# A change to a kernel

A Trainium2 kernel in raw Bass. Each change is traced through the code before it is run; then its result is given, and at the end why.

## The inputs

From the reference program:

~~~python
D_MODEL = 1024
BATCH = 1
SEQ = 1024
DEPTH = 2
LRU_WIDTH = D_MODEL
LRU_HEADS = 8
LRU_HEAD_DIM = LRU_WIDTH // LRU_HEADS
LRU_CONV = 4
LRU_C = 8.0
SC_WIDTH = D_MODEL
SC_HEADS = 8
SC_CONV = 3
POOL_WIDTH = 2 * D_MODEL
POOL_WINDOWS = (2, 4, 8, 16)
POOL_GROUPS = len(POOL_WINDOWS)
POOL_GROUP_DIM = POOL_WIDTH // POOL_GROUPS
EVEN_IN = 2 * LRU_WIDTH + 4 * SC_WIDTH
EVEN_SPLITS = (LRU_WIDTH, 2 * LRU_WIDTH, 2 * LRU_WIDTH + SC_WIDTH,
               2 * LRU_WIDTH + 2 * SC_WIDTH, 2 * LRU_WIDTH + 3 * SC_WIDTH)
N_EVEN = (DEPTH + 1) // 2
N_ODD = DEPTH // 2
EPS = 1e-6
kernel_name = "hybrid_rglru_shortconv_pool_adaln"
_drawn_inputs = setup_inputs
def setup_inputs(seed: int = 0) -> dict:
    key = jax.random.key(seed)
    ks = jax.random.split(key, 21)
    f32 = jnp.float32
    nrm = lambda k, shape, s: jax.random.normal(k, shape, f32) * s
    d = D_MODEL
    u = jax.random.uniform(ks[12], (N_EVEN, LRU_WIDTH), f32, minval=0.9, maxval=0.999)
    return {
        "x": nrm(ks[0], (BATCH, SEQ, d), 1.0),
        "c": nrm(ks[1], (BATCH, d), 1.0),
        "norm_g": 1.0 + nrm(ks[2], (DEPTH, d), 0.05),
        "mod_w": nrm(ks[3], (DEPTH, d, 3 * d), 0.5 * d ** -0.5),
        "mod_b": nrm(ks[4], (DEPTH, 3 * d), 0.02),
        "hy_w_in": nrm(ks[5], (N_EVEN, d, EVEN_IN), d ** -0.5),
        "hy_conv_w": nrm(ks[6], (N_EVEN, LRU_CONV, LRU_WIDTH), LRU_CONV ** -0.5),
        "hy_conv_b": nrm(ks[7], (N_EVEN, LRU_WIDTH), 0.02),
        "lru_w_a": nrm(ks[8], (N_EVEN, LRU_HEADS, LRU_HEAD_DIM, LRU_HEAD_DIM), LRU_HEAD_DIM ** -0.5),
        "lru_b_a": nrm(ks[9], (N_EVEN, LRU_WIDTH), 0.02),
        "lru_w_x": nrm(ks[10], (N_EVEN, LRU_HEADS, LRU_HEAD_DIM, LRU_HEAD_DIM), LRU_HEAD_DIM ** -0.5),
        "lru_b_x": nrm(ks[11], (N_EVEN, LRU_WIDTH), 0.02),
        "lru_lambda": jnp.log(u) - jnp.log1p(-u),
        "sc_conv_w": nrm(ks[13], (N_EVEN, SC_CONV, SC_WIDTH), SC_CONV ** -0.5),
        "hy_w_out": nrm(ks[14], (N_EVEN, LRU_WIDTH + SC_WIDTH, d), (LRU_WIDTH + SC_WIDTH) ** -0.5),
        "pool_w_in": nrm(ks[15], (N_ODD, d, 2 * POOL_WIDTH), d ** -0.5),
        "pool_w_grp": nrm(ks[16], (N_ODD, POOL_GROUPS, POOL_GROUP_DIM, POOL_GROUP_DIM), POOL_GROUP_DIM ** -0.5),
        "pool_b_grp": nrm(ks[17], (N_ODD, POOL_WIDTH), 0.02),
        "pool_scale": 1.0 + nrm(ks[18], (N_ODD, POOL_WIDTH), 0.1),
        "pool_w_out": nrm(ks[19], (N_ODD, POOL_WIDTH, d), POOL_WIDTH ** -0.5),
        "final_g": 1.0 + nrm(ks[20], (d,), 0.05),
    }
def setup_inputs(seed=0):
    import zlib
    import numpy as np
    out = dict(_drawn_inputs(seed))
    spreads = {}
    factors = {'hy_conv_b': 7.742,
     'lru_b_a': 64.0,
     'lru_b_x': 44.723,
     'pool_b_grp': 8.0,
     'pool_scale': 2.941}
    for name, (base, spread) in spreads.items():
        noise = np.random.default_rng([zlib.crc32(name.encode()), seed]).standard_normal(out[name].shape)
        drawn = base * np.exp(spread * noise) if base else spread * noise
        out[name] = __import__('jax').numpy.asarray(drawn.astype(out[name].dtype))
    for name, factor in factors.items():
        out[name] = (out[name] * factor).astype(out[name].dtype)
    return out
~~~

## The kernel

This version passes the check below. Parts that the changes do not touch are left out, as marked.

~~~python
from contextlib import ExitStack
import concourse.bass as bass
from concourse import mybir
F32 = mybir.dt.float32
F32R = mybir.dt.float32r
ALU = mybir.AluOpType
ACT = mybir.ActivationFunctionType
P = 128
SLOTS = 4
RAW = 2
HALF = 512
EPS = 1e-6
LRU_C = 8.0
TINY = 2.0 ** -110
WINDOWS = (2, 4, 8, 16)
PAD = max(WINDOWS)
ROWS_A = (("norm_g", 16), ("mod_b", 48), ("conv_w", 32), ("conv_b", 8), ("b_a", 8), ("b_x", 8), ("lam", 8))
ROWS_B = (("sc_w", 24), ("pool_b", 16), ("pool_scale", 16), ("final_g", 8))
COL = {}
for _name, _n in ROWS_A + ROWS_B:
    COL[_name] = sum(COL[k][1] for k in COL), _n
COL = {k: v[0] for k, v in COL.items()}
NCOL = sum(n for _, n in ROWS_A + ROWS_B)
L0_FIRST = ["xa", "gc", "v", "r", "i", "GM", "ga", "gbp", "gb"]
L0_NEXT = ["xa", "O0", "O1", "gc", "O2", "O3", "v", "O4", "O5", "r", "i", "O6", "O7", "ga", "gbp", "gb"]
L0_UNITS = ["v", "G", "ga", "M0", "gbp", "M1", "WoA", "WoB", "gb", "M2", "xa'", "gc'"]
L0_SPLITS = [u for u in L0_UNITS if u[0] != "M"]
L0_COLS = {"xa": 0, "ga": 1, "gbp": 2, "gc": 3, "v": 4, "gb": 5}
L1_FIRST = ["V0", "V1", "V2", "V3", "G0", "G1", "M0", "M1", "G2", "O0", "O1", "O2", "O3", "G3", "O4", "O5", "O6", "O7",
            "M2", "M3"]
L1_NEXT = ["V0", "Q0", "Q1", "V1", "Q2", "Q3", "V2", "Q4", "Q5", "V3", "Q6", "Q7"] + L1_FIRST[4:]
L1_LAST = L1_NEXT[:-6] + ["M2", "M3", "O4", "O5", "O6", "O7"]
L1_UNITS = ["V2", "V3", "G0", "G1", "WoA", "WoB", "M01", "G2", "G3", "M23", "WoC", "WoD", "V0'", "V1'"]
class Job:
    def __init__(self, const, turn=0, stride=0):
        self.const, self.turn, self.stride = const, turn, stride
        self.slot = const % SLOTS
        assert stride % SLOTS == 0
    @property
    def full(self):
        return self.turn * self.stride + (self.const + 1)
    @property
    def read(self):
        return self.turn * (self.stride // SLOTS) + (self.const // SLOTS + 1)
    @property
    def free(self):
        return None if self.const < SLOTS and self.stride == 0 else self.turn * (self.stride // SLOTS) + self.const // SLOTS
def build(nc, x, c, norm_g, mod_w, mod_b, hy_w_in, hy_conv_w, hy_conv_b, lru_w_a, lru_b_a, lru_w_x, lru_b_x,
          lru_lambda, sc_conv_w, hy_w_out, pool_w_in, pool_w_grp, pool_b_grp, pool_scale, pool_w_out, final_g, out):
    S, D = x.shape[1:]
    KB = D // P
    SB = S // P
    NH = S // HALF
    HEADS = lru_w_a.shape[1]
    GROUPS = len(WINDOWS)
    GB = pool_w_grp.shape[2] // P
    NMOD = 3 * D
    assert S == D == 1024 and KB == HEADS == 8 and GB == 4 and lru_w_a.shape[2] == P
    J_C, J_XT = 0, 1
    J_VEC = J_XT + SB
# ... lines 61 to 73 left out
    J_OUT = J_STAT2 + 1
    def l0_job(name, i, first):
        return Job(J_L0 + L0_FIRST.index(name)) if first else Job(J_L0N + L0_NEXT.index(name), i - 1, len(L0_NEXT))
    def l1_job(name, g, first, last):
        order = L1_LAST if last else L1_NEXT
        return Job(J_L1 + L1_FIRST.index(name)) if first else Job(J_L1N + order.index(name), g - 1, len(order))
    def l0_unit(name, i):
        at = 2 + L0_UNITS.index(name)
        return (at % RAW, i * (16 * len(L0_UNITS) // RAW) + 16 * (at // RAW + 1),
                i * len(L0_SPLITS) + (3 + L0_SPLITS.index(name) if name[0] != "M" else 0), i * len(L0_UNITS) + (at + 1))
    U_L1 = 2 + HEADS * len(L0_UNITS)
    N_L1 = 2 + HEADS * len(L0_SPLITS)
    def l1_unit(name, g):
        at = U_L1 + L1_UNITS.index(name)
        return (at % RAW, g * (16 * len(L1_UNITS) // RAW) + 16 * (at // RAW + 1),
                g * len(L1_UNITS) + (N_L1 + 1 + L1_UNITS.index(name)), g * len(L1_UNITS) + (at + 1))
    with ExitStack() as ctx:
        def sb(name, shape, dt=F32, stack=ctx):
            return stack.enter_context(nc.sbuf_tensor(name, shape, dt))
        def sem(name):
            return ctx.enter_context(nc.semaphore(name))
# ... lines 95 to 97 left out
        w_hi = sb("w_hi", [P, 2, 1024], F32R)
        w_lo = sb("w_lo", [P, 2, 1024], F32R)
# ... lines 100 to 103 left out
        y_hi = sb("y_hi", [P, 2, S], F32R)
# ... lines 105 to 141 left out
        XC, GCS, Z, SC, R, G, TH, A, A2, SGA, SGB = (scr[:, n, :] for n in range(11))
# ... lines 143 to 145 left out
        psum = ctx.enter_context(nc.psum_tensor("psum", [P, SLOTS, 1024], F32))
# ... lines 147 to 154 left out
        psum_full = sem("psum_full")
        evacuated = [sem(f"evacuated{n}") for n in range(SLOTS)]
# ... lines 157 to 191 left out
        gx_done = sem("gx_done")
        th_ready = sem("th_ready")
        a_ready = sem("a_ready")
        a2_ready = sem("a2_ready")
        m2_done = sem("m2_done")
        m_ready = sem("m_ready")
        m_reset = sem("m_reset")
        u_done = sem("u_done")
        scan_done = sem("scan_done")
        sga_ready = sem("sga_ready")
        sgb_ready = sem("sgb_ready")
        y_ready = sem("y_ready")
        yhi_ready = sem("yhi_ready")
        ylo_ready = sem("ylo_ready")
        win_step = sem("win_step")
        d_ready = sem("d_ready")
        dhi_ready = sem("dhi_ready")
        dlo_ready = sem("dlo_ready")
        sg_ready = sem("sg_ready")
        pads = sem("pads")
        def pair_operands(last):
            return (w_hi, w_lo, h_hi, h_lo) if last else (wo_hi, wo_lo, y_hi, y_lo)
        def v(name, n=0, count=1):
            return vec[:, bass.ds(COL[name] + n, count)]
        DIRECT = 5
        def stage_done(unit):
            if unit == DIRECT:
                return stage_summed, 1
            return stage_used, unit + 2 if unit < DIRECT else unit + 1
        block = ctx.enter_context(nc.Block())
        @block.sync
        def _(sp):
# ... lines 224 to 227 left out
            def parameter_rows(name, src):
                n = dict(ROWS_A + ROWS_B)[name]
                dst = rows_a[COL[name]:COL[name] + n, :] if COL[name] < P else rows_b[COL[name] - P:COL[name] - P + n, :]
                outer = " ".join("abc"[:len(src.shape) - 1])
                sp.dma_start(dst, src.rearrange(f"{outer} (r q) -> ({outer} r) q", q=P)).then_inc(rows_in, 16)
# ... lines 233 to 236 left out
            def stage_load(unit):
                part, k = unit // KB, unit % KB
                if unit >= 4:
                    sp.wait_ge(*stage_done(unit - 4))
                rows = mod_w[0][k * P:(k + 1) * P, :]
                if part < 2:
                    src = rows[:, 0:2 * D].rearrange("p (c n) -> p c n", c=2)[:, :, part * HALF:(part + 1) * HALF]
                else:
                    src = rows[:, 2 * D:3 * D].rearrange("p (c n) -> p c n", c=2)
                sp.dma_start(stage[:, unit % 4, :].rearrange("p (c n) -> p c n", c=2), src)\
                  .then_inc(stage_in[unit % 4], 16)
            def raw_load(at, src, blocks):
                sp.dma_start(raw[:, at, :].rearrange("p (k n) -> p k n", k=blocks), src).then_inc(raw_in[at], 16)
            hy_in = hy_w_in[0].rearrange("(k p) n -> p k n", p=P)
            pool_in = pool_w_in[0].rearrange("(k p) n -> p k n", p=P)
            def l0_loads(i, last, names=L0_UNITS):
                for name in names:
                    at, _, _, done = l0_unit(name, i)
# ... lines 255 to 309 left out
            for b in range(SB):
                j = Job(J_OUT + b)
                sp.wait_ge(evacuated[j.slot], j.read)
                sp.dma_start(out[0, b * P:(b + 1) * P, :], ob[:, b, :]).then_inc(out_done, 16)
            sp.wait_ge(out_done, 16 * SB)
        HALVES = [slice(hh * HALF, (hh + 1) * HALF) for hh in range(NH)]
        def h_count(turn, k, hh=NH - 1):
            return turn * KB + k + 1 + sum(first < (turn, k) for first in FIRST_H) + (hh if (turn, k) in FIRST_H else 0)
        FIRST_H = {(0, 0): diag0, (0, KB // 2): x_rows[:, 0, :], (1, 0): scr[:, 8, :]}
        LAM_STEPS = 3
        CONSTS = 6
        @block.gpsimd
        def _(pool):
# ... lines 323 to 332 left out
            for b in range(SB):
                nc.gpsimd.tensor_scalar(diag0[:, b * P:(b + 1) * P], ident[:, :], rstd[:, 0, b:b + 1], None, ALU.mult)\
                  .then_inc(diag0_ready, 1)
            pool.wait_ge(evacuated[Job(J_BC0).slot], Job(J_BC0).read)
            for k in range(KB):
                nc.gpsimd.tensor_tensor(x_rows[:, k, :], xT[:, k, :], bc_sb, ALU.mult).then_inc(xn_ready, 1)
# ... lines 339 to 341 left out
        def _(act):
            def split_hi(dst, unit, n=1024, second=None):
                slot, landed, _, _ = unit
                act.wait_ge(raw_in[slot], landed)
                if second is not None:
                    act.wait_ge(gate_x_in, second)
                nc.scalar.activation(dst, raw[:, slot, 0:n], ACT.Copy).then_inc(hi_done, 1)
            hx_count = [0]
            def load_root():
                nc.scalar.activation(spare[:, :], cst[:, 0:1], ACT.Sqrt).then_inc(root_loaded, 1)
            def squares(k, turn, sq):
                if k >= 2:
                    act.wait_ge(ssq_added, (turn - 1) * (KB - 2) + k - 1)
                nc.scalar.activation(sq[k % 2], xT[:, k, :], ACT.Square).then_inc(sq_ready, 1)
            def last_square(turn, job, sq):
                act.wait_ge(ssq_added, turn * (KB - 2))
                for cols, written, value, done in ((HALVES[0], x_half, turn, sq_half),
                                                   (HALVES[1], evacuated[job.slot], job.read, sq_ready)):
                    act.wait_ge(written, value)
                    nc.scalar.activation(sq[1][:, cols], xT[:, KB - 1, cols], ACT.Square).then_inc(done, 1)
            def root(turn, job):
                act.wait_ge(psum_full, job.full)
                nc.scalar.activation(sd[:, turn, :], psum[:, job.slot, 0:SB], ACT.Sqrt, scale=1.0 / D,
                                     bias=cst[:, 0:1]).then_inc(sd_ready, 1)
            def modulate(turn, hx):
                for k in range(KB):
# ... lines 368 to 379 left out
                    if turn and k == KB - 1:
                        act.wait_ge(evacuated[Job(J_BC1).slot], Job(J_BC1).read)
                    else:
                        act.wait_ge(xn_ready, turn * KB + k + 1)
# ... lines 384 to 386 left out
                    act.wait_ge(hx_ready, hx_count[0])
                    nc.scalar.activation(h_hi[:, k, :], hx[k % len(hx)], ACT.Copy).then_inc(hhi_ready, 1)
            act.wait_ge(evacuated[Job(J_C).slot], Job(J_C).read)
            nc.scalar.activation(ca[:, :], c_col[:, :], ACT.Sigmoid).then_inc(ca_sig, 1)
            act.wait_ge(const_step, CONSTS)
# ... lines 392 to 399 left out
            nc.scalar.activation(sd[:, 0, :], ss[:, :], ACT.Sqrt, scale=1.0 / D, bias=cst[:, 0:1]).then_inc(sd_ready, 1)
            split_hi(w_hi[:, 0, :], (0, 16, None, None))
            act.wait_ge(small, LAM_STEPS)
            nc.scalar.activation(sps[:, 1, :], sps[:, 0, :], ACT.Exp).then_inc(lam_exp, 1)
            j = Job(J_BC0)
            act.wait_ge(psum_full, j.full)
            for b in range(SB - SLOTS, SB):
                act.wait_ge(evacuated[Job(J_XT + b).slot], Job(J_XT + b).read)
            nc.scalar.activation(bc_sb, psum[:, j.slot, :], ACT.Copy).then_inc(evacuated[j.slot], 1)
            split_hi(w_hi[:, 1, :], (1, 16, None, None))
            modulate(0, [x_rows[:, k, :] for k in range(KB)])
            def l0(i, first):
                def job(name):
                    return l0_job(name, i, first)
                def output_rows(m):
                    split_hi(wo_hi[:, m, :], l0_unit(("WoA", "WoB")[m], i))
                act.wait_ge(psum_full, job("xa").full)
                split_hi(w_hi[:, 0, :], l0_unit("v", i))
                if not first:
                    act.wait_ge(gx_done, i)
                nc.scalar.activation(XC, psum[:, job("xa").slot, :], ACT.Identity, scale=v("conv_w", 3 * HEADS + i),
                                     bias=v("conv_b", i)).then_inc(conv0, 1)
                split_hi(g_hi[:, :], l0_unit("G", i), 2 * P, 16 * (i + 1))
                act.wait_ge(evacuated[job("xa").slot], job("xa").read)
                nc.scalar.activation(xc_hi[:, :], XC, ACT.Copy).then_inc(xc_hi_ready, 1)
                act.wait_ge(psum_full, job("gc").full)
                split_hi(w_hi[:, 1, :], l0_unit("ga", i))
                nc.scalar.activation(GCS, psum[:, job("gc").slot, :], ACT.Copy).then_inc(evacuated[job("gc").slot], 1)
                act.wait_ge(psum_full, job("v").full)
                split_hi(w_hi[:, 0, :], l0_unit("gbp", i))
                act.wait_ge(evacuated[job("v").slot], job("v").read)
                if not first:
                    act.wait_ge(y_ready, 2 * i)
                nc.scalar.activation(SC, Z, ACT.Copy, scale=v("sc_w", 2 * HEADS + i)).then_inc(sc0, 1)
                act.wait_ge(psum_full, job("r").full)
                nc.scalar.activation(R, psum[:, job("r").slot, :], ACT.Sigmoid, bias=v("b_a", i))\
                  .then_inc(evacuated[job("r").slot], 1)
                act.wait_ge(psum_full, job("i").full)
                nc.scalar.activation(G, psum[:, job("i").slot, :], ACT.Sigmoid, bias=v("b_x", i))\
                  .then_inc(evacuated[job("i").slot], 1)
                act.wait_ge(evacuated[job("r").slot], job("r").read)
                if first:
                    output_rows(0)
                    act.wait_ge(softplus_ready, 1)
                nc.scalar.activation(TH, R, ACT.Tanh, scale=c8[:, 0, bass.ds(i, 1)]).then_inc(th_ready, 1)
                nc.scalar.activation(A, R, ACT.Exp, scale=c8[:, 1, bass.ds(i, 1)]).then_inc(a_ready, 1)
                act.wait_ge(a_ready, i + 1)
                nc.scalar.activation(A2, A, ACT.Square).then_inc(a2_ready, 1)
                if first:
                    output_rows(1)
                act.wait_ge(m2_done, i + 1)
                nc.scalar.activation(A2, TH, ACT.Sqrt, bias=cst[:, 1:2]).then_inc(m_ready, 1)
                if not first:
                    act.wait_ge(psum_full, job("O7").full)
                    output_rows(0)
                    output_rows(1)
                act.wait_ge(psum_full, job("ga").full)
                split_hi(w_hi[:, 1, :], l0_unit("gb", i))
                nc.scalar.activation(SGA, psum[:, job("ga").slot, :], ACT.Sigmoid).then_inc(sga_ready, 1)
                act.wait_ge(psum_full, job("gbp").full)
                split_hi(w_hi[:, 0, :], l0_unit("xa'", i))
                act.wait_ge(y_ready, 2 * i + 1)
                nc.scalar.activation(y_hi[:, 0, :], SGA, ACT.Copy).then_inc(yhi_ready, 1)
                act.wait_ge(psum_full, job("gb").full)
                nc.scalar.activation(SGB, psum[:, job("gb").slot, :], ACT.Sigmoid).then_inc(sgb_ready, 1)
                split_hi(w_hi[:, 1, :], l0_unit("gc'", i))
                act.wait_ge(y_ready, 2 * i + 2)
                nc.scalar.activation(y_hi[:, 1, :], SGB, ACT.Copy).then_inc(yhi_ready, 1)
            l0(0, True)
            with act.Fori(1, HEADS) as i:
                l0(i, False)
            act.wait_ge(root_loaded, 1)
            load_root()
            sq = (scr[:, 0, :], scr[:, 1, :])
            for k in range(KB - 1):
                act.wait_ge(evacuated[Job(J_L0O + k).slot], Job(J_L0O + k).read)
                squares(k, 1, sq)
            last_square(1, Job(J_L0O + KB - 1), sq)
            root(1, Job(J_STAT1))
            act.wait_ge(modv_ready, 3)
            modulate(1, [scr[:, 4 + n, :] for n in range(4)])
            def l1(g, first, last):
                def job(name):
                    return l1_job(name, g, first, last)
                def unit(name):
                    return l1_unit(name, g)
                def pair_y(n):
                    for m in range(2):
                        j = job(f"M{n + m}")
                        act.wait_ge(evacuated[j.slot], j.read)
                        nc.scalar.activation((y_hi if n == 0 else pair_operands(last)[2])[:, m, :], sg[:, m, :],
                                             ACT.Copy).then_inc(yhi_ready, 1)
                def gates(n):
                    j = job(f"G{n}")
                    act.wait_ge(ylo_ready, GB * g + (2 * HEADS + n - 1))
                    nc.scalar.activation(sg[:, n % 2, :], psum[:, j.slot, :], ACT.Sigmoid).then_inc(sg_ready, 1)
                for n in range(GB):
# ... lines 497 to 499 left out
                    if n or not first:
                        act.wait_ge(dlo_ready, GB * g + n)
                    nc.scalar.activation(vp[:, PAD:], psum[:, j.slot, :], ACT.Copy).then_inc(evacuated[j.slot], 1)
                    act.wait_ge(d_ready, GB * g + (n + 1))
                    nc.scalar.activation(d_hi[:, n, :], vp[:, PAD:], ACT.Copy).then_inc(dhi_ready, 1)
                if not first:
                    act.wait_ge(psum_full, job("Q7").full)
# ... lines 507 to 513 left out
                gates(1)
                act.wait_ge(psum_full, job("M1").full)
                split_hi(w_hi[:, 0, :], unit("G3"))
                pair_y(0)
# ... lines 518 to 526 left out
                else:
                    act.wait_ge(psum_full, job("O7").full)
                    split_hi(wo_hi[:, 0, :], unit("WoC"))
                    split_hi(wo_hi[:, 1, :], unit("WoD"))
# ... lines 531 to 542 left out
            for k in range(KB):
                if k < KB - 1:
                    act.wait_ge(evacuated[Job(J_L1O + k).slot], Job(J_L1O + k).read)
                    squares(k, 2, sq)
                else:
                    last_square(2, Job(J_L1O + k), sq)
                    act.wait_ge(sq_half, 2)
                    act.wait_ge(sq_ready, 2 * KB)
                nc.scalar.activation(xT[:, k, :], xT[:, k, :], ACT.Copy, scale=v("final_g", k)).then_inc(xg_ready, 1)
            root(2, Job(J_STAT2))
            act.wait_ge(evacuated[Job(J_STAT2).slot], Job(J_STAT2).read)
            for b in range(0, SB, 2):
                j = Job(J_OUT + b)
# ... lines 556 to 559 left out
        def _(dve):
            smalls = [0]
            def step(ins):
                smalls[0] += 1
                ins.then_inc(small, 1)
                dve.wait_ge(small, smalls[0])
            def split_lo(dst, hi, unit, n=1024):
                slot, _, done, _ = unit
                dve.wait_ge(hi_done, done)
                nc.vector.tensor_tensor(dst, raw[:, slot, 0:n], hi.bitcast(F32), ALU.subtract).then_inc(unit_done, 1)
# ... lines 570 to 579 left out
            def add_unit(dst, src, k, signal):
                nc.vector.scalar_tensor_tensor(out=dst, in0=src, scalar=ca[:, bass.ds(k, 1)], in1=dst, op0=ALU.mult,
                                               op1=ALU.add).then_inc(signal, 1)
            def modulation(layer, blocks, job):
                lo, hi = blocks
                dve.wait_ge(psum_full, job.full)
                at = COL["mod_b"] + layer * 3 * KB
                nc.vector.tensor_tensor(modv[:, layer, lo:hi], psum[:, job.slot, 0:hi - lo],
                                        vec[:, at + lo:at + hi], ALU.add).then_inc(evacuated[job.slot], 1)
            def scale_norm(layer, job):
                dve.wait_ge(evacuated[job.slot], job.read)
                nc.vector.scalar_tensor_tensor(out=gsc[:, layer, :], in0=modv[:, layer, KB:2 * KB], scalar=1.0,
                                               in1=vec[:, COL["norm_g"] + layer * KB:COL["norm_g"] + (layer + 1) * KB],
                                               op0=ALU.add, op1=ALU.mult).then_inc(modv_ready, 1)
            def sum_squares(k, turn, sq, ssq):
                dve.wait_ge(sq_ready, (turn - 1) * KB + k + 1)
                if k == 0:
                    ins = nc.vector.tensor_copy(ssq, sq[0])
                else:
                    dve.wait_ge(ssq_added, (turn - 1) * (KB - 2) + k)
                    ins = nc.vector.tensor_tensor(ssq, ssq, sq[k % 2], ALU.add)
                ins.then_inc(ssq_added, 1)
            def last_block(turn, job, sq):
                for cols, done in ((HALVES[0], x_half), (HALVES[1], evacuated[job.slot])):
                    if done is x_half:
                        dve.wait_ge(psum_full, job.full)
                    nc.vector.scalar_tensor_tensor(out=xT[:, KB - 1, cols], in0=psum[:, job.slot, cols],
                                                   scalar=modv[:, turn - 1, 3 * KB - 1:3 * KB], in1=xT[:, KB - 1, cols],
                                                   op0=ALU.mult, op1=ALU.add).then_inc(done, 1)
                for cols, ready, value in ((HALVES[0], sq_half, turn), (HALVES[1], sq_ready, turn * KB)):
                    dve.wait_ge(ready, value)
                    nc.vector.tensor_tensor(sq[0][:, cols], sq[0][:, cols], sq[1][:, cols], ALU.add)\
                      .then_inc(last_sum, 1)
            def inverse(turn, job):
                dve.wait_ge(sd_ready, turn + 1)
                done, value = (evacuated[job.slot], job.read) if job else (rstd_ready, 1)
                nc.vector.reciprocal(rstd[:, turn, :], sd[:, turn, :]).then_inc(done, 1)
                dve.wait_ge(done, value)
            def diagonals(turn, diag):
                for b in range(SB):
                    nc.vector.tensor_scalar(diag[:, b * P:(b + 1) * P], ident[:, :], rstd[:, turn, b:b + 1], None,
                                            ALU.mult).then_inc(diag_ready, 1)
# ... lines 622 to 639 left out
            def normalize_first(hh, hx):
                ready, value = (bc_half, 2) if hh == 0 else (psum_full, Job(J_BC1).full)
                dve.wait_ge(ready, value)
                done, value = (xn_half, 1) if hh == 0 else (xn_ready, KB + 1)
                nc.vector.tensor_tensor(hx[0][:, HALVES[hh]], xT[:, 0, HALVES[hh]], psum[:, Job(J_BC1).slot, HALVES[hh]],
                                        ALU.mult).then_inc(done, 1)
                dve.wait_ge(done, value)
            def normalize(turn, job, hx):
                h_low(0, turn, hx)
                for k in range(1, KB + 2):
                    if k < KB:
                        if k >= 4:
                            dve.wait_ge(h_ready, h_count(turn, k - 4))
                        nc.vector.tensor_tensor(hx[k % 4], xT[:, k, :], psum[:, job.slot, :], ALU.mult)\
                          .then_inc(xn_ready if k < KB - 1 else evacuated[job.slot], 1)
                    if k >= 3:
                        h_low(k - 2, turn, hx)
            def softplus():
                e, ratio, square, series, result = (sps[:, n, :] for n in (1, 2, 3, 4, 5))
                terms = 9
                dve.wait_ge(lam_exp, 1)
                step(nc.vector.tensor_scalar(series, e, 2.0, None, ALU.add))
                step(nc.vector.reciprocal(ratio, series))
                step(nc.vector.tensor_tensor(ratio, ratio, e, ALU.mult))
                step(nc.vector.tensor_tensor(square, ratio, ratio, ALU.mult))
                step(nc.vector.tensor_scalar(series, square, 1.0 / (2 * terms + 1), None, ALU.mult))
                for n in range(terms - 1, 0, -1):
                    step(nc.vector.scalar_tensor_tensor(out=series, in0=series, scalar=1.0 / (2 * n + 1), in1=square,
                                                        op0=ALU.add, op1=ALU.mult))
                step(nc.vector.scalar_tensor_tensor(out=series, in0=series, scalar=1.0, in1=ratio, op0=ALU.add,
                                                    op1=ALU.mult))
                step(nc.vector.tensor_scalar(result, v("lam", 0, HEADS), -1.0, 0.0, ALU.mult, ALU.max))
                step(nc.vector.scalar_tensor_tensor(out=result, in0=series, scalar=2.0, in1=result, op0=ALU.mult,
                                                    op1=ALU.add))
                step(nc.vector.tensor_scalar(c8[:, 0, :], result, LRU_C, None, ALU.mult))
                nc.vector.tensor_scalar(c8[:, 1, :], result, -LRU_C, None, ALU.mult).then_inc(softplus_ready, 1)
            def stage_add(unit):
                part, k = unit // KB, unit % KB
                dve.wait_ge(stage_in[unit % 4], 16 * (unit // 4 + 1))
                if unit == 2 * KB:
                    dve.wait_ge(xn_ready, KB)
                    nc.vector.tensor_scalar(gate_acc, stage[:, 0, :], ca[:, 0:1], None, ALU.mult).then_inc(stage_used, 1)
                    return
                dve.wait_ge(stage_used, stage_done(unit)[1] - 1)
                add_unit(mod_acc[:, part * D:(part + 1) * D] if part < 2 else gate_acc, stage[:, unit % 4, :], k,
                         stage_used)
            def modulation_half(half):
                job, blocks = Job(J_MOD0 + half), slice(half * KB // 2, (half + 1) * KB // 2)
                dve.wait_ge(psum_full, job.full)
                nc.vector.tensor_tensor(modv[:, 0, 0:2 * KB].rearrange("p (c k) -> p c k", c=2)[:, :, blocks],
                                        psum[:, job.slot, 0:KB].rearrange("p (c k) -> p c k", c=2),
                                        v("mod_b", 0, 2 * KB).rearrange("p (c k) -> p c k", c=2)[:, :, blocks], ALU.add)\
                  .then_inc(evacuated[job.slot], 1)
                dve.wait_ge(evacuated[job.slot], job.read)
                nc.vector.scalar_tensor_tensor(out=gsc[:, 0, blocks], in0=modv[:, 0, KB:2 * KB][:, blocks], scalar=1.0,
                                               in1=v("norm_g", 0, KB)[:, blocks], op0=ALU.add, op1=ALU.mult)\
                  .then_inc(modv_ready, 1)
# ... lines 697 to 702 left out
            nc.vector.tensor_copy(vec[:, :], psum[:, j.slot, 0:NCOL]).then_inc(evacuated[j.slot], 1)
            dve.wait_ge(evacuated[j.slot], j.read)
            step(nc.vector.tensor_scalar(sps[:, 0, :], v("lam", 0, HEADS), -1.0, None, ALU.mult))
            step(nc.vector.tensor_tensor(sps[:, 0, :], sps[:, 0, :], v("lam", 0, HEADS), ALU.min))
# ... lines 707 to 726 left out
            def residual(k, layer, job):
                dve.wait_ge(psum_full, job.full)
                nc.vector.scalar_tensor_tensor(out=xT[:, k, :], in0=psum[:, job.slot, :],
                                               scalar=modv[:, layer, 2 * KB + k:2 * KB + k + 1], in1=xT[:, k, :],
                                               op0=ALU.mult, op1=ALU.add).then_inc(evacuated[job.slot], 1)
            def add_mod(i, chunk):
                slot, landed, _, done = l0_unit(f"M{chunk}", i)
                dve.wait_ge(raw_in[slot], landed)
                dve.wait_ge(unit_done, done - 1)
                add_unit(mod_acc[:, chunk * D:(chunk + 1) * D], raw[:, slot, :], i, unit_done)
            def l0(i, first):
                def job(name):
                    return l0_job(name, i, first)
                def outs(*blocks):
                    if not first:
                        for k in blocks:
                            residual(k, 0, job(f"O{k}"))
                def output_rows(m):
                    split_lo(wo_lo[:, m, :], wo_hi[:, m, :], l0_unit(("WoA", "WoB")[m], i))
                split_lo(w_lo[:, 0, :], w_hi[:, 0, :], l0_unit("v", i))
                xa = job("xa")
                dve.wait_ge(conv0, i + 1)
                for n, back in enumerate((1, 2, 3)):
                    if n:
                        dve.wait_ge(conv_tap, 2 * i + n)
                    nc.vector.scalar_tensor_tensor(out=XC[:, back:], in0=psum[:, xa.slot, 0:S - back],
                                                   scalar=v("conv_w", (3 - back) * HEADS + i), in1=XC[:, back:],
                                                   op0=ALU.mult, op1=ALU.add)\
                      .then_inc(conv_tap if n < 2 else evacuated[xa.slot], 1)
                split_lo(g_lo[:, :], g_hi[:, :], l0_unit("G", i), 2 * P)
                outs(0, 1)
                if first:
# ... lines 759 to 761 left out
                nc.vector.tensor_tensor(xc_lo[:, :], XC, xc_hi[:, :].bitcast(F32), ALU.subtract).then_inc(xc_ready, 1)
                split_lo(w_lo[:, 1, :], w_hi[:, 1, :], l0_unit("ga", i))
                if first:
                    stage_add(3 * KB - 2)
                    stage_add(3 * KB - 1)
                    dve.wait_ge(mod_zero, 1)
                add_mod(i, 0)
                outs(2, 3)
                gc, vj = job("gc"), job("v")
                dve.wait_ge(evacuated[gc.slot], gc.read)
                dve.wait_ge(psum_full, vj.full)
                nc.vector.tensor_tensor(Z, psum[:, vj.slot, :], GCS, ALU.mult).then_inc(evacuated[vj.slot], 1)
                split_lo(w_lo[:, 0, :], w_hi[:, 0, :], l0_unit("gbp", i))
                if first:
                    softplus()
                add_mod(i, 1)
                if first:
                    output_rows(0)
                outs(4)
                dve.wait_ge(sc0, i + 1)
                for n, back in enumerate((1, 2)):
                    if n:
                        dve.wait_ge(sc_tap, 2 * i + 1)
                    nc.vector.scalar_tensor_tensor(out=SC[:, back:], in0=Z[:, 0:S - back],
                                                   scalar=v("sc_w", (2 - back) * HEADS + i), in1=SC[:, back:],
                                                   op0=ALU.mult, op1=ALU.add).then_inc(sc_tap, 1)
                outs(5)
                if first:
                    modulation(0, (2 * KB, 3 * KB), job("GM"))
                    dve.wait_ge(evacuated[job("GM").slot], job("GM").read)
                ij = job("i")
                dve.wait_ge(evacuated[ij.slot], ij.read)
                nc.vector.tensor_tensor(G, G, XC, ALU.mult).then_inc(gx_done, 1)
                dve.wait_ge(th_ready, i + 1)
# ... lines 796 to 799 left out
                    output_rows(1)
                outs(6, 7)
                dve.wait_ge(m_ready, i + 1)
                nc.vector.memset(A2[:, 0:1], 1.0).then_inc(m_reset, 1)
                dve.wait_ge(m_reset, i + 1)
                dve.wait_ge(gx_done, i + 1)
                nc.vector.tensor_tensor(G, G, A2, ALU.mult).then_inc(u_done, 1)
                dve.wait_ge(u_done, i + 1)
                nc.vector.tensor_tensor_scan(R, A, G, 0.0, ALU.mult, ALU.add).then_inc(scan_done, 1)
                if not first:
                    output_rows(0)
                    output_rows(1)
                split_lo(w_lo[:, 1, :], w_hi[:, 1, :], l0_unit("gb", i))
                ga = job("ga")
                dve.wait_ge(sga_ready, i + 1)
                nc.vector.tensor_tensor(SGA, psum[:, ga.slot, :], SGA, ALU.mult).then_inc(evacuated[ga.slot], 1)
                dve.wait_ge(evacuated[ga.slot], ga.read)
                dve.wait_ge(scan_done, i + 1)
                nc.vector.tensor_tensor(SGA, SGA, R, ALU.mult).then_inc(y_ready, 1)
                add_mod(i, 2)
                split_lo(w_lo[:, 0, :], w_hi[:, 0, :], l0_unit("xa'", i))
                gbp = job("gbp")
                dve.wait_ge(psum_full, gbp.full)
                dve.wait_ge(sc_tap, 2 * i + 2)
                nc.vector.tensor_tensor(SC, psum[:, gbp.slot, :], SC, ALU.mult).then_inc(evacuated[gbp.slot], 1)
                dve.wait_ge(yhi_ready, 2 * i + 1)
                nc.vector.tensor_tensor(y_lo[:, 0, :], SGA, y_hi[:, 0, :].bitcast(F32), ALU.subtract)\
                  .then_inc(ylo_ready, 1)
                gb = job("gb")
                dve.wait_ge(sgb_ready, i + 1)
                nc.vector.tensor_tensor(SGB, psum[:, gb.slot, :], SGB, ALU.mult).then_inc(evacuated[gb.slot], 1)
                dve.wait_ge(evacuated[gb.slot], gb.read)
                dve.wait_ge(evacuated[gbp.slot], gbp.read)
                nc.vector.tensor_tensor(SGB, SGB, SC, ALU.mult).then_inc(y_ready, 1)
                split_lo(w_lo[:, 1, :], w_hi[:, 1, :], l0_unit("gc'", i))
                dve.wait_ge(yhi_ready, 2 * i + 2)
                nc.vector.tensor_tensor(y_lo[:, 1, :], SGB, y_hi[:, 1, :].bitcast(F32), ALU.subtract)\
                  .then_inc(ylo_ready, 1)
            l0(0, True)
            with dve.Fori(1, HEADS) as i:
                l0(i, False)
            modulation(1, (0, 2 * KB), Job(J_MOD1))
            scale_norm(1, Job(J_MOD1))
            sq, ssq = (scr[:, 0, :], scr[:, 1, :]), scr[:, 2, :]
            for k in range(KB - 1):
                residual(k, 0, Job(J_L0O + k))
# ... lines 846 to 860 left out
            def l1(g):
                first, last = g == 0, g == GROUPS - 1
                def job(name):
                    return l1_job(name, g, first, last)
                def unit(name):
                    return l1_unit(name, g)
                def window_step(ins):
                    sums[0] += 1
                    ins.then_inc(win_step, 1)
                    dve.wait_ge(win_step, sums[0])
                def queued(*blocks):
                    if not first:
                        for k in blocks:
                            residual(k, 1, job(f"Q{k}"))
                def outs(*blocks):
                    for k in blocks:
                        residual(k, 1, job(f"O{k}"))
                def pool_block(n):
                    vj = job(f"V{n}")
                    dve.wait_ge(evacuated[vj.slot], vj.read)
                    src, width, turn = vp, 1, 0
                    while width < WINDOWS[g]:
# ... lines 883 to 891 left out
                def pool_lo(n):
                    dve.wait_ge(dhi_ready, GB * g + n + 1)
                    nc.vector.tensor_tensor(d_lo[:, n, :], vp[:, PAD:], d_hi[:, n, :].bitcast(F32), ALU.subtract)\
                      .then_inc(dlo_ready, 1)
                def gates(n):
                    j = job(f"G{n}")
                    dve.wait_ge(sg_ready, GB * g + n + 1)
                    nc.vector.scalar_tensor_tensor(out=sg[:, n % 2, :], in0=psum[:, j.slot, :],
                                                   scalar=v("pool_scale", GB * g + n), in1=sg[:, n % 2, :],
                                                   op0=ALU.mult, op1=ALU.mult).then_inc(evacuated[j.slot], 1)
                def mixed(n):
                    j, gj = job(f"M{n}"), job(f"G{n}")
                    dve.wait_ge(evacuated[gj.slot], gj.read)
                    dve.wait_ge(psum_full, j.full)
                    nc.vector.scalar_tensor_tensor(out=sg[:, n % 2, :], in0=psum[:, j.slot, :],
                                                   scalar=v("pool_b", GB * g + n), in1=sg[:, n % 2, :],
                                                   op0=ALU.add, op1=ALU.mult).then_inc(evacuated[j.slot], 1)
                def mixed_lo(n):
                    dve.wait_ge(yhi_ready, 2 * HEADS + GB * g + n + 1)
                    hi, lo = (y_hi, y_lo) if n < 2 else pair_operands(last)[2:]
                    nc.vector.tensor_tensor(lo[:, n % 2, :], sg[:, n % 2, :], hi[:, n % 2, :].bitcast(F32),
                                            ALU.subtract).then_inc(ylo_ready, 1)
# ... lines 914 to 967 left out
        def _(pe):
            def take(job):
                if job.const >= SLOTS or not isinstance(job.turn, int):
                    pe.wait_ge(evacuated[job.slot], job.free)
            def products(dst, whi, wlo, xhi, xlo, first, last):
                for hh in range(NH):
                    cols = slice(hh * HALF, (hh + 1) * HALF)
                    nc.tensor.matmul(dst[:, cols], whi, xhi[:, cols], start=first, stop=False)
                    nc.tensor.matmul(dst[:, cols], whi, xlo[:, cols], start=False, stop=False)
                for hh in range(NH):
                    cols = slice(hh * HALF, (hh + 1) * HALF)
                    ins = nc.tensor.matmul(dst[:, cols], wlo, xhi[:, cols], start=False, stop=last)
                return ins
            def product(job, blocks):
                take(job)
                for n, block in enumerate(blocks):
                    ins = products(psum[:, job.slot, :], *block, n == 0, n == len(blocks) - 1)
                ins.then_inc(psum_full, 1)
            def weights(slot):
                return [(w_hi[:, slot, k * P:(k + 1) * P], w_lo[:, slot, k * P:(k + 1) * P], h_hi[:, k, :],
                         h_lo[:, k, :]) for k in range(KB)]
            def project(job, slot):
                product(job, weights(slot))
            def first_projects(jobs, turn, half, second_unit):
# ... lines 992 to 1009 left out
                for k, n in order:
# ... lines 1011 to 1014 left out
                    if k == KB - 1:
                        ins.then_inc(psum_full, 1)
            def out_project(job, k, operands=(wo_hi, wo_lo, y_hi, y_lo)):
                whi, wlo, yhi, ylo = operands
                product(job, [(whi[:, m, k * P:(k + 1) * P], wlo[:, m, k * P:(k + 1) * P], yhi[:, m, :], ylo[:, m, :])
                              for m in range(2)])
            def column_sums(job, acc, blocks):
                take(job)
                for n in range(blocks):
                    ins = nc.tensor.matmul(psum[:, job.slot, n:n + 1], acc[:, n * P:(n + 1) * P], ones[:, 0:1],
                                           start=True, stop=True)
                ins.then_inc(psum_full, 1)
            def square_sums(job, turn, last, part):
                if not last:
                    take(job)
                    pe.wait_ge(ssq_added, turn * (KB - 2))
                for b in range(SB):
                    if last and b % (SB // NH) == 0:
                        pe.wait_ge(last_sum, NH * (turn - 1) + b // (SB // NH) + 1)
                    ins = nc.tensor.matmul(psum[:, job.slot, b:b + 1], part[:, b * P:(b + 1) * P], ones[:, 0:1],
                                           start=not last and b == 0, stop=last, skip_group_check=True)
                if last:
                    ins.then_inc(psum_full, 1)
            def broadcast(job, diag, ready):
                take(job)
                for hh in range(NH):
                    pe.wait_ge(ready, (hh + 1) * SB // NH)
                    cols = slice(hh * HALF, (hh + 1) * HALF)
                    nc.tensor.matmul(psum[:, job.slot, cols], ones[:, :], diag[:, cols], start=True, stop=True)\
                      .then_inc(psum_full if hh == NH - 1 else bc_half, 1)
# ... lines 1045 to 1080 left out
            def l0(i, first):
                for name in (L0_FIRST if first else L0_NEXT):
                    j = l0_job(name, i, first)
                    if name[0] == "O":
                        k = int(name[1])
                        if k == 0:
                            pe.wait_ge(ylo_ready, 2 * i)
                            pe.wait_ge(unit_done, l0_unit("WoB", i - 1)[3])
                        out_project(j, k)
                    elif name == "GM":
                        pe.wait_ge(*stage_done(3 * KB - 1))
                        column_sums(j, gate_acc, KB)
                    elif name in ("r", "i"):
                        if name == "r":
                            pe.wait_ge(xc_ready, i + 1)
                            pe.wait_ge(unit_done, l0_unit("G", i)[3])
                        at = slice(0, P) if name == "r" else slice(P, 2 * P)
                        product(j, [(g_hi[:, at], g_lo[:, at], xc_hi[:, :], xc_lo[:, :])])
                    else:
                        slot = ("xa", "gc", "v", "ga", "gbp", "gb").index(name) % 2
                        if name not in ("xa", "gc"):
                            pe.wait_ge(unit_done, l0_unit(name, i)[3])
                        elif first:
                            continue
                        else:
                            pe.wait_ge(unit_done, l0_unit(name + "'", i - 1)[3])
                        project(j, slot)
            l0(0, True)
            with pe.Fori(1, HEADS) as i:
                l0(i, False)
            pe.wait_ge(unit_done, l0_unit("M2", HEADS - 1)[3])
            column_sums(Job(J_MOD1), mod_acc, 2 * KB)
            pe.wait_ge(ylo_ready, 2 * HEADS)
            pe.wait_ge(unit_done, l0_unit("WoB", HEADS - 1)[3])
            for k in range(KB):
                out_project(Job(J_L0O + k), k)
# ... lines 1117 to 1120 left out
            def l1(g, first, last):
                for name in (L1_FIRST if first else L1_LAST if last else L1_NEXT):
                    j = l1_job(name, g, first, last)
                    n = int(name[1])
                    if name[0] in "QO":
# ... lines 1126 to 1128 left out
                        elif n == 0:
                            pe.wait_ge(ylo_ready, GB * g + (2 * HEADS + 2))
                            pe.wait_ge(unit_done, l1_unit("WoB", g)[3])
                        out_project(j, n)
                    elif name[0] == "M":
# ... lines 1134 to 1140 left out
                    else:
# ... lines 1142 to 1144 left out
                        elif first:
                            if n:
                                pe.wait_ge(unit_done, l0_unit("xa'", HEADS - 1)[3])
                                for half in range(2):
                                    first_projects((Job(J_L1), Job(J_L1 + 1)), 1, half,
# ... lines 1150 to 1162 left out
            def to_rows(b, blocks):
                j = Job(J_OUT + b)
                if 0 in blocks:
                    take(j)
                for k in blocks:
                    ins = nc.tensor.transpose(psum[:, j.slot, k * P:(k + 1) * P], xT[:, k, b * P:(b + 1) * P],
                                              ident[:, :])
                if KB - 1 in blocks:
                    ins.then_inc(psum_full, 1)
# ... lines 1172 to 1182 left out
_INS = ["x", "c", "norm_g", "mod_w", "mod_b", "hy_w_in", "hy_conv_w", "hy_conv_b", "lru_w_a", "lru_b_a", "lru_w_x",
        "lru_b_x", "lru_lambda", "sc_conv_w", "hy_w_out", "pool_w_in", "pool_w_grp", "pool_b_grp", "pool_scale",
        "pool_w_out", "final_g"]
def kernel(**inputs):
# ... lines 1187 to 1191 left out
    for name in _INS:
        a = np.ascontiguousarray(inputs[name])
        arrays[f"in_{name}"] = a
        args.append(nc.dram_tensor(f"in_{name}", a.shape, mybir.dt.from_np(a.dtype), kind="ExternalInput").ap())
    out = nc.dram_tensor("out", arrays["in_x"].shape, F32, kind="ExternalOutput").ap()
# ... lines 1197 to 1200 left out
~~~

## The check

Each version is built for the chip and then run in the instruction-level simulator with its race detector on. The run must end, and the outputs must be finite and agree with the reference within bounds. A version can fail by a data race, a semaphore race, a deadlock, NaN or inf, wrong values, a read of memory that it has not written, or a refusal by the build. The simulator fills memory that was never written with NaN and refuses most reads of bytes that still belong to an earlier tile.

## Change 1, to the kernel above

~~~diff
--- before.py
+++ after.py
@@ -201,6 +201,7 @@
         sga_ready = sem("sga_ready")
         sgb_ready = sem("sgb_ready")
         y_ready = sem("y_ready")
+        sc_gated = sem("sc_gated")
         yhi_ready = sem("yhi_ready")
         ylo_ready = sem("ylo_ready")
         win_step = sem("win_step")
@@ -428,8 +429,6 @@
                 act.wait_ge(psum_full, job("v").full)
                 split_hi(w_hi[:, 0, :], l0_unit("gbp", i))
                 act.wait_ge(evacuated[job("v").slot], job("v").read)
-                if not first:
-                    act.wait_ge(y_ready, 2 * i)
                 nc.scalar.activation(SC, Z, ACT.Copy, scale=v("sc_w", 2 * HEADS + i)).then_inc(sc0, 1)
                 act.wait_ge(psum_full, job("r").full)
                 nc.scalar.activation(R, psum[:, job("r").slot, :], ACT.Sigmoid, bias=v("b_a", i))\
@@ -458,12 +457,12 @@
                 nc.scalar.activation(SGA, psum[:, job("ga").slot, :], ACT.Sigmoid).then_inc(sga_ready, 1)
                 act.wait_ge(psum_full, job("gbp").full)
                 split_hi(w_hi[:, 0, :], l0_unit("xa'", i))
-                act.wait_ge(y_ready, 2 * i + 1)
+                act.wait_ge(y_ready, i + 1)
                 nc.scalar.activation(y_hi[:, 0, :], SGA, ACT.Copy).then_inc(yhi_ready, 1)
                 act.wait_ge(psum_full, job("gb").full)
                 nc.scalar.activation(SGB, psum[:, job("gb").slot, :], ACT.Sigmoid).then_inc(sgb_ready, 1)
                 split_hi(w_hi[:, 1, :], l0_unit("gc'", i))
-                act.wait_ge(y_ready, 2 * i + 2)
+                act.wait_ge(evacuated[job("gb").slot], job("gb").read)
                 nc.scalar.activation(y_hi[:, 1, :], SGB, ACT.Copy).then_inc(yhi_ready, 1)
             l0(0, True)
             with act.Fori(1, HEADS) as i:
@@ -826,11 +825,12 @@
                 nc.vector.tensor_tensor(y_lo[:, 0, :], SGA, y_hi[:, 0, :].bitcast(F32), ALU.subtract)\
                   .then_inc(ylo_ready, 1)
                 gb = job("gb")
+                dve.wait_ge(psum_full, gb.full)
+                dve.wait_ge(evacuated[gbp.slot], gbp.read)
+                nc.vector.tensor_tensor(SC, psum[:, gb.slot, :], SC, ALU.mult).then_inc(sc_gated, 1)
+                dve.wait_ge(sc_gated, i + 1)
                 dve.wait_ge(sgb_ready, i + 1)
-                nc.vector.tensor_tensor(SGB, psum[:, gb.slot, :], SGB, ALU.mult).then_inc(evacuated[gb.slot], 1)
-                dve.wait_ge(evacuated[gb.slot], gb.read)
-                dve.wait_ge(evacuated[gbp.slot], gbp.read)
-                nc.vector.tensor_tensor(SGB, SGB, SC, ALU.mult).then_inc(y_ready, 1)
+                nc.vector.tensor_tensor(SGB, SGB, SC, ALU.mult).then_inc(evacuated[gb.slot], 1)
                 split_lo(w_lo[:, 1, :], w_hi[:, 1, :], l0_unit("gc'", i))
                 dve.wait_ge(yhi_ready, 2 * i + 2)
                 nc.vector.tensor_tensor(y_lo[:, 1, :], SGB, y_hi[:, 1, :].bitcast(F32), ALU.subtract)\
~~~

### Trace

1. The hunks, in order.
 a. A new semaphore `sc_gated`.
 b. ACT, in `l0`: the wait on `y_ready` at `2 * i` before the SC write is removed. It touches SC and Z.
 c. ACT: the wait before `y_hi[:, 0, :]` goes from `2 * i + 1` to `i + 1`.
 d. ACT: the wait before `y_hi[:, 1, :]` becomes `evacuated[gb.slot]` at `gb.read`.
 e. DVE: PSUM slot gb is now multiplied into SC, signalling `sc_gated`. Then SGB is multiplied by SC, signalling `evacuated[gb.slot]`. The waits are `psum_full`, `evacuated[gbp.slot]`, `sc_gated` and `sgb_ready`. The old `y_ready` increment goes.

2. Semaphore `sc_gated`. DVE increments it once per trip and waits `i + 1`. Trip 0 leaves 1, trip 4 leaves 5, trip 7 leaves 8. One engine issues both increment and wait, and each increment is waited for before the next is issued, so no other increment can meet the wait. The name is defined once and used only on this path.

3. Counts of `y_ready`. The remaining printed increment is `nc.vector.tensor_tensor(SGA, SGA, R, ALU.mult).then_inc(y_ready, 1)`, once per trip. In trip 0 ACT waits 1, in trip 4 it waits 5, in trip 7 it waits 8, and each value is reached exactly by that trip's SGA product. Could another engine still expect two per trip? No printed line outside `l0` waits on it. The body of `l0_loads` is left out, so the printed lines are what this check covers.

4. Removed wait before `nc.scalar.activation(SC, Z, ...)`. The threat is that ACT overwrites SC in trip i while DVE still reads the SC of trip i-1. The last reader is `nc.vector.tensor_tensor(SGB, SGB, SC, ALU.mult).then_inc(evacuated[gb.slot], 1)`. ACT waited for that increment in trip i-1, before `y_hi[:, 1, :]`, and the SC write comes later in ACT's stream. For i = 1 the wait of trip 0 covers it, for i = 4 that of trip 3, for i = 7 that of trip 6. Z was written before `evacuated[v.slot]`, which ACT still awaits. Hunk b is covered.

5. Is `evacuated[gb.slot]` at `gb.read` an unambiguous signal? In `L0_NEXT` gb has index 15; indices 3, 7 and 11 (gc, O4, O6) share its slot. Each of those jobs increments once, and PE's `take` admits the next only after the previous increment. A trip adds 4 to this slot, matching `stride // SLOTS` = 16 / 4. In `L0_FIRST` gb has index 8, and the sharing jobs are index 4 (GM... corrected: index 3 is r, index 4 is i) and index 0, each incrementing once. The `gb.read` value is therefore met only by gb's own increment, now on the final SGB product. ACT's reading of SGB after it sees the finished product.

6. RAW chain on DVE. SC was tapped (`sc_tap` at `2 * i + 2` is awaited), then multiplied by gbp with an increment on `evacuated[gbp.slot]`, which is awaited before the new in-place product. That product is awaited through `sc_gated` before the SGB product. SGB was written by ACT and is awaited through `sgb_ready`. The result is sigmoid(gb) · (gb · (gbp · SC)), the same expression regrouped, so rounding alone changes. Each new instruction has at most one PSUM tensor input on VectorE and writes SBUF fp32, which is legal.

7. Reuse of the PSUM slot by PE. The increment that frees gb comes after `sc_gated` (DVE's read complete) and `sgb_ready` (ACT's read complete). PE cannot refill the slot too early.

8. Deadlock. DVE waits `psum_full` at gb.full. PE issues gb after `unit_done` for "gb", whose `split_lo` stands earlier on DVE, and the slot's previous user is freed earlier too. ACT's Sigmoid needs `psum_full` and, ahead of it, `y_ready` at `i + 1` and a data copy, all satisfied earlier. DVE's `yhi_ready` wait at `2 * i + 1` precedes and is met by ACT's first copy. ACT's last wait needs `sgb_ready`, which ACT raised before it. No cycle shows.

9. Two engines on the gb slot. Formerly DVE read `psum[:, gb.slot, :]` only after `dve.wait_ge(sgb_ready, i + 1)`, which followed ACT's read. Now the order on the two engines is:
 ACT: `act.wait_ge(psum_full, job("gb").full)`, then `nc.scalar.activation(SGB, psum[:, job("gb").slot, :], ACT.Sigmoid).then_inc(sgb_ready, 1)`.
 DVE: `dve.wait_ge(psum_full, gb.full)`, `dve.wait_ge(evacuated[gbp.slot], gbp.read)`, then `nc.vector.tensor_tensor(SC, psum[:, gb.slot, :], SC, ALU.mult)`.
 Does another wait separate them? The `evacuated[gbp.slot]` increment comes from DVE itself. The `yhi_ready` increment at `2 * i + 1` comes from ACT's copy before its Sigmoid, so it places DVE's read after that copy only. The next DVE wait involving the Sigmoid, `sgb_ready`, now stands after the PSUM read. In the other direction, ACT waits on nothing from the SC product until after its Sigmoid. Both reads hang on the same `psum_full` value and are otherwise unordered.

10. Size of the overlap. The slot is 1024 fp32, 4 KiB per partition, so two banks, on all 128 partitions, and both instructions walk both banks from column 0. DVE first does `y_lo[:, 0, :]`, which takes about a microsecond for 1024 columns. PE still needs its gb product, 48 matmuls of 512 columns, after gbp, so both engines can be parked at `psum_full` and start nearly together. This repeats in every trip 0 to 7. The Trainium skill's "PSUM — Partial Sum Buffer" says ScalarE and VectorE on one bank and quadrant together raise a collision, reads against reads included, and that colliding readers mostly get wrong data. Neither engine stalls for the other.

11. Comparison with sibling paths as a check on the finding: ga reads PSUM on DVE after `sga_ready`, xa after `conv0`, and layer 1's gates after `sg_ready`. Each of these shared slots has an ACT-to-DVE wait between the two reads. Only the gb slot loses it.

12. Weighing. Counts, reuse of SC, slot release and arithmetic hold. The one opening is the simultaneous read of the gb banks by ACT and DVE, already possible in trip 0 and likely there. The forecast is a PSUM bank conflict; the residual doubt is whether the detector counts two reads of one bank.

Verdict before the run: it fails with a data race (chance of passing: 13 in 100).

### Result

The version failed with a data race.

~~~text
PsumBankConflict: PSUM bank conflict (core 0): DVE READ(psum) and the earlier Activation READ(psum) both use PSUM bank 2, partitions 0-31, and nothing orders them: the earlier instruction is Activation instruction #52 and engine DVE is only synchronized with Activation instructions through #51.
Prior Instruction I-600 : ACT Activation wait:S[psum_full]>=22 out=[dt.float32@scr_set+10240:[[11264, 128], [1, 1024]]] in=[dt.float32@psum_set+1024:[[4096, 128], [1, 1024]], 0, 1, 0] func=ActivationFunctionType.Sigmoid  update:S[sgb_ready]++1
Current Instruction I-1393 : DVE TensorTensor wait:S[evacuated0]>=6 out=[dt.float32@scr_set+3072:[[11264, 128], [1, 1024]]] in=[dt.float32@psum_set+1024:[[4096, 128], [1, 1024]], dt.float32@scr_set+3072:[[11264, 128], [1, 1024]]] op=AluOpType.mult  update:S[sc_gated]++1
~~~

## Trying a fix

Step 9 found this: Activation #52, the `sgb_ready` Sigmoid, and DVE's `sc_gated` product meet in PSUM bank 2, with DVE synchronized only through #51. The repair must put `sgb_ready` before DVE's PSUM read; this also implies `psum_full`, and the regrouped product stays.

~~~diff
--- before.py
+++ after.py
@@ -826,9 +826,8 @@
                   .then_inc(ylo_ready, 1)
                 gb = job("gb")
-                dve.wait_ge(psum_full, gb.full)
+                dve.wait_ge(sgb_ready, i + 1)
                 dve.wait_ge(evacuated[gbp.slot], gbp.read)
                 nc.vector.tensor_tensor(SC, psum[:, gb.slot, :], SC, ALU.mult).then_inc(sc_gated, 1)
                 dve.wait_ge(sc_gated, i + 1)
-                dve.wait_ge(sgb_ready, i + 1)
                 nc.vector.tensor_tensor(SGB, SGB, SC, ALU.mult).then_inc(evacuated[gb.slot], 1)
                 split_lo(w_lo[:, 1, :], w_hi[:, 1, :], l0_unit("gc'", i))
~~~

The Sigmoid's completion now precedes DVE's read of slot gb, in the first trip and in the loop. It needs only `psum_full`, earlier raw loads and `y_ready` at `i + 1`, all reached without the SC product, so no cycle appears. No count changes, and `sgb_ready` still precedes the SGB product. The remaining risk is a left-out line that still expects two `y_ready` increments per trip, or a later ordering fault hidden by the first stop; both seem unlikely. Chance of passing: 91 in 100.

The patched version passed the check.

The run confirms that DVE's gb read now follows ACT's Sigmoid, in trip 0 and in the loop; the patched version was not run on a chip. It cures the fault and keeps the regrouping, giving up only the overlap of the two gb reads.

The forecast's "needs only" is too narrow: the Sigmoid also stands behind earlier ACT waits such as `act.wait_ge(m2_done, i + 1)`. Dropping the `psum_full` wait was not tested alone. The word "must" in the try is too strict: making ACT's Sigmoid wait for `sc_gated` at `i + 1` would order the two reads as well, though that was not run.

## Why change 1 failed

The deciding rule is in the Trainium skill's "PSUM — Partial Sum Buffer": two engines on one bank and quadrant must be ordered, reads included. Before the change, `dve.wait_ge(sgb_ready, i + 1)` stood ahead of DVE's gb read and gave that order.

By that page a chip would be harmed too: overlapping reads raise `PSUM_COLLISION` and mostly return wrong data.

The trace in hindsight. The forecast of a failure was right, and by the right cause. Step 9 decided it: it placed DVE's gb read after the `yhi_ready` copy but before `sgb_ready`, which is what the message reports. The doubt in step 12, whether the detector counts two reads of one bank, is settled: it does.

Step 3 checked `y_ready` on printed lines only. The patched version keeps the new `y_ready` count and runs to its end, so no left-out line hangs on the old one.

To carry over. When two engines access one PSUM bank and quadrant, check that a wait orders the two accesses themselves, in either direction, even if both are reads. A wait that stands only before the use of ScalarE's result in SBUF does not order VectorE's earlier PSUM read.
